# A change to a kernel

A Trainium2 kernel in Tile. Each change is traced through the code before it is run; then its result is given, and at the end why.

## The inputs

From the reference program:

~~~python
D_MODEL = 1024
BATCH = 1
SEQ = 512
DEPTH = 2
MOBA_HEAD_DIM = 128
MOBA_HEADS = D_MODEL // (2 * MOBA_HEAD_DIM)
MOBA_BLOCK = 256
MOBA_TOPK = 3
MOBA_QBLOCK = 32
GLA_DV = 128
GLA_HEADS = D_MODEL // (2 * GLA_DV)
GLA_DK = GLA_DV // 2
GLA_GATE_RANK = 16
GLA_GATE_NORM = 16.0
GLA_CHUNK = 64
GDN_DK = 128
GDN_DV = 128
GDN_HEADS = D_MODEL // GDN_DV
GDN_CONV = 4
GDN_CHUNK = 64
RPE_BUCKETS = 32
RPE_MAX_DIST = 2048
N_EXPERTS = 64
TOP_K = 6
N_GROUPS = 8
TOPK_GROUPS = 4
D_EXPERT = 256
D_SHARED = 256
ROUTED_SCALE = 2.5
MOE_BLOCK = 128
DEEPNORM_ALPHA = float((2 * DEPTH) ** 0.25)
DEEPNORM_BETA = float((8 * DEPTH) ** -0.25)
LN_EPS = 1e-5
NORM_EPS = 1e-6
N_EVEN = (DEPTH + 1) // 2
N_ODD = DEPTH // 2
MOBA_W = MOBA_HEADS * MOBA_HEAD_DIM
GLA_QK_W = GLA_HEADS * GLA_DK
GLA_V_W = GLA_HEADS * GLA_DV
EVEN_SPLITS = (MOBA_W, MOBA_W, MOBA_W, GLA_QK_W, GLA_QK_W, GLA_V_W, GLA_V_W, GLA_GATE_RANK)
EVEN_IN = sum(EVEN_SPLITS)
EVEN_MIX = MOBA_W + GLA_V_W
~~~

The reference program's inputs, by name, type and shape:

~~~text
x: float32 [1, 512, 1024]
c: float32 [1, 1024]
rpe_bias: float32 [32, 4]
ada_w: float32 [2, 1024, 6144]
ada_b: float32 [2, 6144]
ln_mix_g: float32 [2, 1024]
ln_mix_b: float32 [2, 1024]
ln_ffn_g: float32 [2, 1024]
ln_ffn_b: float32 [2, 1024]
ev_w_in: float32 [1, 1024, 3088]
ev_gk_w2: float32 [1, 16, 256]
ev_gk_b: float32 [1, 256]
ev_norm: float32 [1, 128]
ev_w_out: float32 [1, 1024, 1024]
od_w_in: float32 [1, 1024, 4112]
od_conv_w: float32 [1, 4, 3072]
od_a_log: float32 [1, 8]
od_dt_bias: float32 [1, 8]
od_norm: float32 [1, 128]
od_w_out: float32 [1, 1024, 1024]
moe_router_w: float32 [2, 1024, 64]
moe_router_b: float32 [2, 64]
moe_w_gate: float32 [2, 64, 1024, 256]
moe_w_up: float32 [2, 64, 1024, 256]
moe_w_down: float32 [2, 64, 256, 1024]
sh_w_gate: float32 [2, 1024, 256]
sh_w_up: float32 [2, 1024, 256]
sh_w_down: float32 [2, 256, 1024]
~~~

## The kernel

This version passes the check below. Parts that the changes do not touch are left out, as marked.

~~~python
import math
from contextlib import ExitStack
import numpy as np
import concourse.bass as bass
import concourse.tile as tile
from concourse import mybir
from concourse.bass import ds
F32 = mybir.dt.float32
FR = mybir.dt.float32r
BF = mybir.dt.bfloat16
I32 = mybir.dt.int32
AF = mybir.ActivationFunctionType
OP = mybir.AluOpType
PSUM = bass.MemoryType.PSUM
P = 128
D = 1024
KT = 8
S = 512
TT = 4
HD = 128
E = 64
# ... lines 22 to 33 stand in the diff
NORM_EPS = 1e-6
BIG = 1e30
TOP = 3e38
NT4 = 15
OOB = 4096.0
ALONE = SINGLE + FULL
def blocks():
    alone = [((k, 0, P),) for k in range(ALONE)]
    pairs, k = [], ALONE
    for n, w in WIDTHS:
# ... lines 44 to 52 stand in the diff
def const_array():
    i = np.arange(P)
    r, c = i[:, None], i[None, :]
    same = (r // 64) == (c // 64)
    cols = {
        "ident": r == c,
        "ones": np.ones((P, P)),
        "upper": r <= c,
        "lower": r > c,
        "supper": r < c,
        "u64": (r <= c) & same,
        "u64s": ((r <= c) & same) / 16.0,
        "l64s": ((r > c) & same) / 16.0,
        "mask_up": np.where(c >= r, 0.0, -BIG),
        "mask_lo": np.where(c < r, 0.0, BIG),
        "flip": r + c == P - 1,
        "iota": np.broadcast_to(c, (P, P)),
        "id16": (r % 16) == np.arange(16)[None, :],
        "mask32": ((r % 32) < 16) & (np.arange(32)[None, :] >= 16),
        "half0": (r % 32) < 16,
        "half1": (r % 32) >= 16,
        "part": np.broadcast_to(r, (P, 1)),
        "tile": np.broadcast_to(np.arange(TT) - 32.0, (P, TT)),
    }
    dist = np.arange(640) - 128
    d = np.maximum(dist, 0)
    large = 16 + np.floor(np.log(np.maximum(d, 16) / 16.0) / math.log(128.0) * 16 + 1e-9).astype(int)
    bucket = np.where(d < 16, d, np.minimum(large, 31))
    onehot = np.zeros((P, 640))
    onehot[bucket[dist >= 0], np.nonzero(dist >= 0)[0]] = 1.0
    onehot[32, dist < 0] = 1.0
    cols["onehot"] = onehot[:, ::-1]
    at, parts, n = {}, [], 0
    for k, v in cols.items():
        at[k] = (n, n + v.shape[1])
        n += v.shape[1]
        parts.append(np.asarray(v, np.float32))
    return np.ascontiguousarray(np.concatenate(parts, 1)), at
def side(*parts):
    live = [[s[0] if s else 0.0, 1.0 / n, k, g] for k, (g, n, *s) in enumerate(parts)]
    while live:
        p = min(live)
        if next(p[3], live) is live:
            live.remove(p)
        else:
            yield
        p[0] += p[1]
def merge(*parts):
    for _ in side(*parts):
        pass
class Kernel:
    def __init__(self, ctx, tc, d, tap=None, upto=99):
        self.ctx, self.tc, self.nc, self.d = ctx, tc, tc.nc, d
        self.tap = tap or (lambda *a: None)
        self.upto = upto
    def pool(self, name, bufs=1, ctx=None, **kw):
        return (ctx or self.ctx).enter_context(self.tc.tile_pool(name=name, bufs=bufs, reuse_waits="tile", **kw))
    def setup(self):
        nc, d = self.nc, self.d
        self.cp = self.pool("const")
        self.small = self.pool("small")
        self.ring = self.pool("ring")
        self.ws = self.pool("ws")
        self.x4 = self.pool("x4")
        self.ps = self.pool("ps", space=PSUM)
        self.fill_on = False
        _, at = const_array()
        n = at["onehot"][0]
        self.call = self.cp.tile([P, n], F32, name="call")
        c8 = self.cp.tile([P, KT], F32, name="c8")
        nc.scalar.dma_start(c8, d["c"].rearrange("b (p k) -> p (b k)", k=KT))
        nc.scalar.dma_start(self.call, d["consts"][:, :n])
        self.c = {k: self.call[:, a:b] for k, (a, b) in at.items() if b <= n}
        self.ident = self.c["ident"]
        self.cact = self.cp.tile([P, KT], F32, name="cact")
        nc.scalar.activation(self.cact, c8, AF.Silu)
        self.mhalf = self.cp.tile([P, 16], F32, name="mhalf")
        nc.vector.memset(self.mhalf, -0.5)
        self.lncol = self.cp.tile([P, 4, 2, KT], F32, name="lncol")
        self.abcol = self.cp.tile([P, 2, 6, KT], F32, name="abcol")
        self.mod = self.cp.tile([P, 2, 6, KT], F32, name="mod")
    def columns(self):
# ... lines 135 to 143 left out
        for k, n in enumerate(("ln_mix_g", "ln_mix_b", "ln_ffn_g", "ln_ffn_b")):
# ... lines 145 to 153 left out
        return self.ps.tile([P, n], dt, tag=tag, name="ps_" + tag, bufs=self.PB[tag])
# ... lines 155 to 158 left out
        return self.ring.tile([P, 2048], F32, tag="w", name="wslot", bufs=self.NRING)
# ... lines 160 to 164 left out
    def split(self, v, eng=None):
        nc = self.nc
        _, k, n = v.shape
        hi = self.ws.tile([P, k, n], FR, tag="whi", name="whi", bufs=2, padded_shape=[P, k, 2048 // k])
        lo = self.ws.tile([P, k, n], FR, tag="wlo", name="wlo", bufs=2, padded_shape=[P, k, 2048 // k])
# ... lines 170 to 172 left out
    def mm3(self, out, pairs):
        n = len(pairs)
        for i, ((ah, al), (bh, bl)) in enumerate(pairs):
# ... lines 176 to 183 left out
    def ada_slabs(self, l, g, pool, ends, slot=None, acc=None):
# ... lines 185 to 218 left out
    def rows_here(self, new, which, l):
        t = []
        for k in range(2):
            t.append(new("lnrow"))
            self.row(t[k], self.lncol[:, 2 * which + k, l, :])
        return t
    def rows_next(self, new, which, l, nxt):
# ... lines 226 to 233 left out
        for k in range(2):
            t.append(new("lnrow"))
# ... lines 236 to 279 left out
    def out_project(self, mixed, w_out, grow, xsrc, fill):
# ... lines 281 to 285 left out
        for t in range(TT):
# ... lines 287 to 289 left out
            self.x.append(x)
        for q in (0, 1, 2):
            ws = [self.split(self.slab(w_out, 256 * (q + k), 256)) for k in range(1 + q // 2)]
            fill()
            for t in range(TT):
                for k, w in enumerate(ws):
                    cs = slice(256 * (q + k), 256 * (q + k) + 256)
                    pt = self.ptile("mm")
# ... lines 298 to 301 left out
    def new_mixed(self):
        return [self.x4.tile([P, D], F32, tag="x", name="mixed", bufs=TT) for _ in range(TT)]
    def mixer0(self, hT, t4, fill):
# ... lines 305 to 316 left out
                pt = self.ptile("mm")
# ... lines 318 to 365 left out
                pt = self.ptile("mm")
# ... lines 367 to 372 left out
                pt = self.ptile("mm")
# ... lines 374 to 381 left out
        def gla():
            qe, ke, kn, eb = G["qe"], G["ke"], G["kn"], G["eb"]
            Sst = [new("Sst", [P, 8, P]) for _ in range(2)]
# ... lines 385 to 437 left out
                    pt = self.ptile("mm")
# ... lines 439 to 442 left out
        def biases():
# ... lines 444 to 447 left out
            tab = new("tab", [P, 1024])
            onehot = new("onehot", [P, 640])
            nc.scalar.dma_start(onehot, d["consts"][:, -640:])
            for a, b in ((0, 512), (512, 640)):
                pt = self.ptile("sm")
                nc.tensor.matmul(pt[:4, :b - a], rb, onehot[:33, a:b], start=True, stop=True)
                nc.vector.tensor_copy(tab[:4, a:b], pt[:4, :b - a])
            nc.scalar.dma_start(tabd, tab[:4, :640])
# ... lines 456 to 490 left out
        gv = [new("gv", [P, TT, 256]) for _ in range(2)]
# ... lines 492 to 495 left out
        next(gg)
# ... lines 497 to 507 left out
            pt = self.ptile("mm")
# ... lines 509 to 531 left out
        pt = self.ptile("mm")
# ... lines 533 to 556 left out
    def mixer1(self, hT, t4, st, gate, onorm, cr, hp):
# ... lines 558 to 566 left out
        pt = self.ptile("mm")
# ... lines 568 to 592 left out
        for k, n in enumerate(("upper", "lower", "ones")):
# ... lines 594 to 653 left out
                pt = self.ptile("mm")
# ... lines 655 to 658 left out
    def gdn_n(self, G, p):
# ... lines 660 to 666 left out
        for i, x in enumerate((kr, qr)):
# ... lines 668 to 683 left out
        for i, n in enumerate(("beta", "bg", "egl")):
# ... lines 685 to 690 left out
        for j in range(2):
# ... lines 692 to 704 left out
            dec.append((er, dt, dn))
# ... lines 706 to 718 left out
            pK, pQ = self.ptile("mm"), self.ptile("mm")
# ... lines 720 to 741 left out
            pt = self.ptile("mm")
# ... lines 743 to 757 left out
        M = 8
# ... lines 759 to 783 left out
        A, M, (T, V, Y) = p["A"], 8, p["inv"]
# ... lines 785 to 884 left out
    def route(self, l, hT, wp, M, w):
# ... lines 886 to 890 left out
        pt = self.ptile("mm")
# ... lines 892 to 938 left out
        place, placeb = self.places(M, wp)
# ... lines 940 to 946 left out
        ps = self.ptile("tr")
# ... lines 948 to 977 left out
    def share(self, M):
        nc = self.nc
        cnt, posm, k = M["count"], M["posm"], ALONE
        over = M["pool"].tile([P, TT, max(m for m, _ in WIDTHS)], F32, name="over")
# ... lines 982 to 992 left out
    def places(self, M, wp):
# ... lines 994 to 1002 left out
        nc.vector.tensor_scalar(key[:, :SINGLE], iota[:, :SINGLE], -1.0, 2048.0, op0=OP.mult, op1=OP.add)
# ... lines 1004 to 1019 left out
        nc.vector.tensor_copy(M["order"], pe[:1, :E])
# ... lines 1021 to 1026 left out
        ex, oh, nb = w[:L, :2 * E], w[:L, 2 * E:5 * E].rearrange("p (k e) -> p k e", e=E), w[:E, 5 * E:5 * E + 4]
# ... lines 1028 to 1052 left out
    def slots_of(self, M, pos, vals, places):
        nc, ohs = self.nc, []
        for j in places:
            oh = self.tab.tile([P, TT, P], BF, tag="oh", name="oh", bufs=2)
            for t in range(TT):
                nc.vector.tensor_scalar(oh[:, t], self.c["iota"], pos[:, t, j:j + 1], None, op0=OP.is_equal)
            ohs.append(oh)
# ... lines 1060 to 1062 left out
        for j, oh in zip(places, ohs):
            for t in range(TT):
                nc.tensor.matmul(o, oh[:, t], vals[:, t, j], start=(j == places[0] and t == 0),
                                 stop=(j == places[-1] and t == TT - 1))
        s = self.tab.tile([P, 5], F32, tag="sv", name="sv", bufs=2)
        nc.vector.tensor_copy(s, o)
        t1 = self.tab.tile([P, 3], F32, tag="t1", name="t1", bufs=8)
        idx = self.tab.tile([P, 1], I32, tag="idx", name="idx", bufs=8)
        a, wt, tok = t1[:, 0:1], t1[:, 1:2], t1[:, 2:3]
        nc.vector.scalar_tensor_tensor(a, s[:, 1:2], 128.0, s[:, 0:1], op0=OP.mult, op1=OP.add)
        nc.vector.tensor_scalar(idx, a, OOB, None, op0=OP.add)
        nc.vector.tensor_scalar(tok, a, OOB, None, op0=OP.add)
        nc.vector.tensor_scalar(wt, s[:, 2:3], s[:, 3:4], s[:, 4:5], op0=OP.add, op1=OP.add)
        yield idx, wt, tok
    def gather(self, M, idx, w, tok):
        xg = M["xg"][M["n"] % len(M["xg"])]
        M["n"] += 1
        self.nc.gpsimd.indirect_dma_start(out=xg, out_offset=None, in_=M["hd"],
                                          in_offset=bass.IndirectOffsetOnAxis(ap=idx, axis=0),
                                          bounds_check=S - 1, oob_is_err=False)
        return {"xg": xg, "wt": w, "tok": tok}
    def weight(self, M, l, e, j, slot=None):
        src, k = self.d[("moe_w_gate", "moe_w_up", "moe_w_down")[j]], (KT, KT, 2)[j]
        src = src[l, e] if isinstance(e, int) else src[l, ds(e, 1)].rearrange("o a b -> (o a) b")
        v = (self.eslot(M) if slot is None else slot).rearrange("p (k c) -> p k c", k=k)
        self.nc.sync.dma_start(v, src.rearrange("(p k) c -> p k c", k=k))
        return v
    def turn(self, M, G):
        nc = self.nc
        xT = G["xT"] = M["pool"].tile([P, KT, P], F32, tag="xT", name="xT", bufs=2)
        xv = G["xg"].rearrange("p (c k) -> p k c", k=KT)
        for g in range(2):
            pt = self.ptile("tr")
            for k in range(4):
                nc.tensor.transpose(pt[:, k * P:(k + 1) * P], xv[:, 4 * g + k, :], self.ident)
            nc.scalar.activation(xT[:, 4 * g:4 * g + 4], pt.rearrange("p (k c) -> p k c", k=4), AF.Copy)
    def widen(self, M, G):
        nc, xT = self.nc, G["xT"]
        pg = self.ptile("mm")
        h = G["h"] = M["pool"].tile([P, FE], F32, tag="hh", name="hh", bufs=2)
        for j in range(2):
            cs = slice(FE * j, FE * j + FE)
            for i in range(KT):
                for a, n, w in G["w"]:
                    nc.tensor.matmul(pg[a:a + n, cs], xT[:, i, a:a + n], w[j][:, i], start=(i == 0), stop=(i == KT - 1))
            if j == 0:
                nc.scalar.activation(h, pg[:, cs], AF.Silu)
                yield
            else:
                nc.vector.scalar_tensor_tensor(h, h, G["wt"], pg[:, cs], op0=OP.mult, op1=OP.mult)
    def turn_back(self, M, G):
        nc = self.nc
        pt = self.ptile("sm")
        hv = G["h"].rearrange("p (c k) -> p k c", k=2)
        for k in range(2):
            nc.tensor.transpose(pt[:, k * P:(k + 1) * P], hv[:, k, :], self.ident)
        G["hT"] = M["pool"].tile([P, 2, P], F32, tag="hT", name="hT", bufs=2)
        nc.vector.tensor_copy(G["hT"].rearrange("p k c -> p (k c)"), pt[:, :2 * P])
    def narrow(self, M, G):
        nc, hT, pool = self.nc, G["hT"], M["pool"]
        if "y" not in G:
            G["y"] = [pool.tile([P, D], FR, tag=n, name=n, bufs=2) for n in ("yh", "yl")]
            G["oh"] = pool.tile([P, TT, P], FR, tag="ohs", name="ohs", bufs=2)
        (yh, yl), oh = G["y"], G["oh"]
        for h in range(2):
            py = self.ptile("mm")
            cs = slice(512 * h, 512 * h + 512)
            for k in range(2):
                for a, n, w in G["w"]:
                    nc.tensor.matmul(py[a:a + n], hT[:, k, a:a + n], w[2][:, k, cs], start=(k == 0), stop=(k == 1))
            y = self.wk("y")
            nc.vector.tensor_mul(y, py, M["grow"][:, cs])
            nc.scalar.activation(yh[:, cs], y, AF.Copy)
            nc.vector.tensor_sub(yl[:, cs], y, yh[:, cs].bitcast(F32))
        for t in range(TT):
            nc.vector.tensor_scalar(oh[:, t], self.c["iota"], G["tok"], float(-P * t), op0=OP.subtract, op1=OP.is_equal)
    def combine(self, Gs, t, h):
        nc, cs = self.nc, slice(512 * h, 512 * h + 512)
        po = self.ptile("tr")
        for i, G in enumerate(Gs):
            for k, y in enumerate(G["y"]):
# ... lines 1144 to 1158 stand in the diff
        parts = [self.wk("sh") for _ in range(2)]
        def gate(t):
            pt = self.ptile("mm")
            self.project(pt[:, :FE], hT, t, wg)
            hh = wp.tile([P, FE], F32, tag="shh", name="shh", bufs=2)
            nc.scalar.activation(hh, pt[:, :FE], AF.Silu)
            return hh
        def up(t, hh):
            pt = self.ptile("mm")
            self.project(pt[:, :FE], hT, t, wu)
            nc.vector.tensor_mul(hh, hh, pt[:, :FE])
            pt = self.ptile("tr")
            hv = hh.rearrange("p (c k) -> p k c", k=2)
            for k in range(2):
                nc.tensor.transpose(pt[:, k * P:(k + 1) * P], hv[:, k, :], self.ident)
            nc.vector.tensor_copy(parts[t // 2][:, 256 * (t % 2):256 * (t % 2) + 256], pt[:, :256])
        for t in range(0, TT, 2):
            for u in [(t + k, gate(t + k)) for k in range(2)]:
                up(*u)
        return [p[:, 256 * k:256 * k + 256].rearrange("p (k c) -> p k c", k=2) for p in parts for k in range(2)]
    def shared_end(self, t, h, parts, wd):
        nc = self.nc
        cs = slice(512 * h, 512 * h + 512)
        py = self.ptile("mm")
        for k in range(2):
            nc.tensor.matmul(py, parts[t][:, k], wd[:, k, cs], start=(k == 0), stop=(k == 1))
        nc.vector.tensor_add(self.x[t][:, cs], py, self.x[t][:, cs])
    def moe_in(self, l, new, rows, here):
        nc, tc = self.nc, self.tc
        M = self.M = {"hd": tc.dram_tile([S, D], F32, name=f"hd{l}"), "n": 0}
        hT = self.new_hT()
        for t in range(TT):
            h = new("h")
            mv = self.ln_stats(self.x[t])
            self.ln_next(self.x[t], mv, rows, h)
            self.ln_shift(mv)
            self.ln_here(self.x[t], mv, here, nc.gpsimd, nc.gpsimd)
            self.tap(f"x1_{l}_{t}", self.x[t])
            nc.gpsimd.tensor_scalar(self.x[t], self.x[t], ALPHA, 0.0, op0=OP.mult, op1=OP.add)
            nc.scalar.dma_start(M["hd"][t * P:(t + 1) * P], h)
            self.put_hT(hT, t, h)
        return hT
    def moe(self, l, hT, nxt, pre=None):
        nc, pool, M = self.nc, self.tab, self.M
        M["posm"] = pool.tile([P, TT, E], F32, tag="posm", name="posm")
        tb = M["tb"] = pool.tile([P, 2 * D], BF, tag="tb", name="tb")
        n = TT * E
        M["vals"] = tb[:, :5 * n].rearrange("p (t e c) -> p t e c", t=TT, e=E)
        M["mb"] = tb[:, 6 * n:7 * n].rearrange("p (t e) -> p t e", t=TT)
        M["base"] = tb[:, 7 * n:7 * n + 2 * LANES].bitcast(F32)
        lists = pool.tile([P, 2 * E + LANES + 2], F32, tag="lists", name="lists")
        M["count"] = lists[:, E + LANES + 2:]
        M["order"], M["list"] = lists[0:1, :E].bitcast(I32), lists[0:1, E:E + LANES + 1].bitcast(I32)
        M["cnt"] = lists[:E, E + LANES + 1:E + LANES + 2]
        grow = M["grow"] = pool.tile([P, D], F32, tag="grow", name="grow")
        wd = M["wd"] = pool.tile([P, 2, D], F32, tag="wd", name="wd")
        M["xg"] = [pool.tile([P, D], F32, name=f"xg{k}") for k in range(NXG)]
        for t in M["xg"]:
            nc.gpsimd.memset(t, 0.0)
        W, G, at, nsl = [], [], [], [0]
        NB = len(BLOCKS)
        def slots():
            if nsl[0] < NB:
                g = self.slots_of(M, M["posm"], M["vals"], [x[0] for x in BLOCKS[nsl[0]]])
                nsl[0] += 1
                yield next(g)
                at.append(next(g))
            yield
# ... lines 1227 to 1241 stand in the diff
            wr = self.split(self.slab(self.d["moe_router_w"][l], 0, E))
            ws = [self.slab(self.d[n][l], 0, FE) for n in ("sh_w_gate", "sh_w_up")]
            self.route(l, hT, wp, M, wr)
            for b in range(SINGLE):
# ... lines 1246 to 1253 stand in the diff
            parts = self.shared(l, hT, wp, ws)
            self.tap(f"posm{l}", M["posm"])
        self.hes.close()
        with ExitStack() as es:
            M["pool"] = self.pool(f"exp{l}", ctx=es)
            todo, units = [], []
            for _ in range(NXG - SINGLE):
                merge((slots(), 2))
                ahead()
            merge((slots(), 2))
            for b in range(NB + 1):
# ... lines 1265 to 1271 stand in the diff
                    up = self.widen(M, G[b])
                    next(up)
                if b > 0:
                    self.turn_back(M, G[b - 1])
                if b + 1 < NB:
                    ahead()
                    self.turn(M, G[b + 1])
                for u in units[:4]:
                    u()
                if up:
                    next(up, None)
                next(sl, None)
                for u in units[4:]:
                    u()
                units = []
                if b > 0:
                    self.narrow(M, G[b - 1])
                    todo.append(G[b - 1])
                if b == NB - 2 and pre:
                    pre(False)
                if b == NB - 8:
                    wds = [wd[:, 1], wd[:, 0]]
                    new = lambda n: wds.pop()
                    M["rows"] = self.rows_here(new, 1, l) if nxt is None else self.rows_next(new, 1, l, nxt)
                if len(todo) == 2 or todo and b >= NB - 1:
                    units += [lambda g=todo, t=t, h=h: self.combine(g, t, h) for t in range(TT) for h in range(2)]
# ... lines 1298 to 1305 stand in the diff
                for u in units[2 * t:2 * t + 2]:
                    u()
            def stats(t):
                M["mv"].append(self.ln_stats(self.x[t]))
            mv = M["mv"]
            def norm(t, eng, eng2):
                x = self.x[t]
                nc.scalar.activation(x, x, AF.Identity, bias=mv[t][:, 3:4], scale=mv[t][:, 2:3])
                eng.tensor_mul(x, x, M["rows"][0])
                yield
                eng2.tensor_add(x, x, M["rows"][1])
                nc.sync.dma_start(self.d["out"][0][t * P:(t + 1) * P], x)
                yield
            with self.tc.manual_schedule(engines={mybir.EngineType.DVE, mybir.EngineType.Pool}):
                first = norm(0, nc.gpsimd, nc.gpsimd)
                for t in range(TT):
                    sums(t)
                    if nxt and t:
                        self.ln_next(self.x[t - 1], mv[t - 1], M["rows"], M["h"][t - 1])
                    stats(t)
                    if nxt and t == 0:
                        pre(True)
                    if not nxt and t:
                        self.ln_shift(mv[t - 1])
                        if t < 3:
                            next(first)
                if nxt:
                    self.ln_next(self.x[3], mv[3], M["rows"], M["h"][3])
                else:
                    merge((norm(1, nc.vector, nc.vector), 1))
                    merge((norm(2, nc.vector, nc.gpsimd), 1))
                    self.ln_shift(mv[3])
                    merge((norm(3, nc.vector, nc.vector), 1))
    def moe_end(self, l, xd, early):
        nc, M = self.nc, self.M
        hT = self.new_hT()
        for t in range(TT):
            self.put_hT(hT, t, M["h"][t])
            early(hT, t)
        r = self.tab.tile([P, 2048], F32, tag="w2", name="here", bufs=NW2)
        r = [r[:, D:], r[:, :D]]
        here = self.rows_here(lambda n: r.pop(), 1, l)
        for t in range(TT):
            eng = (nc.vector, nc.gpsimd)[t // 2]
            self.ln_shift(M["mv"][t])
            self.ln_here(self.x[t], M["mv"][t], here, eng, eng)
            nc.scalar.dma_start(xd[t * P:(t + 1) * P], self.x[t])
        return hT
    def extra(self, M, l):
        nc, tc, pool = self.nc, self.tc, M["pool"]
        n = nc.values_load(M["list"][0:1, 0:1], min_val=0, max_val=LANES)
        ws = [self.slot()] + [self.tab.tile([P, 2048], F32, tag="w2", name="xw", bufs=NW2) for _ in range(2)]
        y, oh = (self.ws.tile([P, 2048], FR, tag=n, name=n, bufs=2) for n in ("whi", "wlo"))
        with tc.For_i(0, n, 1) as i:
            q = nc.values_load(M["list"][0:1, ds(i + 1, 1)], min_val=0, max_val=E - 1)
            e = nc.values_load(M["order"][0:1, ds(q, 1)], min_val=0, max_val=E - 1)
            b = pool.tile([P, 1], F32, name="xb")
            pos = pool.tile([P, TT, 1], F32, name="xpos")
            vals = pool.tile([P, TT, 1, 5], BF, name="xvals")
            nc.vector.tensor_copy(b, M["base"][:, ds(i, 1)])
            nc.vector.tensor_copy(vals, M["vals"][:, :, ds(q, 1), :])
            nc.vector.tensor_scalar(pos, M["posm"][:, :, ds(q, 1)], b, None, op0=OP.subtract)
            G = self.gather(M, *list(self.slots_of(M, pos, vals, [0]))[1])
            G["w"] = [(0, P, [self.weight(M, l, e, j, ws[j]) for j in range(3)])]
            G["y"], G["oh"] = [y[:, :D], y[:, D:]], oh[:, :TT * P].rearrange("p (t s) -> p t s", t=TT)
            self.turn(M, G)
            for _ in self.widen(M, G):
                pass
            self.turn_back(M, G)
            self.narrow(M, G)
            for t in range(TT):
                for h in range(2):
                    self.combine([G], t, h)
    def start(self, hT, t4):
        nc, d = self.nc, self.d
        xT = [t4.tile([P, 2, S], F32, tag="t4", name="xT") for _ in range(4)]
        for t in range(TT):
            x = t4.tile([P, D], F32, tag="t4", name="x0")
            nc.scalar.dma_start(x, d["x"][0, t * P:(t + 1) * P])
            xv = x.rearrange("p (c k) -> p k c", k=KT)
# ... lines 1386 to 1424 left out
    def run(self):
# ... lines 1426 to 1430 left out
        with ExitStack() as es:
            t4 = self.pool("t40", bufs=NT4, ctx=es)
# ... lines 1433 to 1436 left out
            def fill(n=3):
                for _ in range(n):
# ... lines 1439 to 1447 left out
            while len(todo) > 2:
# ... lines 1449 to 1453 left out
            while todo or queue:
# ... lines 1455 to 1458 left out
        self.tab = self.pool("tab0", ctx=tes)
        wg = []
        def pre(last):
            if last:
                wg[0] = self.split(wg[0], nc.gpsimd)
            else:
                wg.append(self.slab(d["od_w_in"][0], 3072, 256))
# ... lines 1466 to 1475 left out
        for k, n in enumerate(("od_a_log", "od_dt_bias")):
# ... lines 1477 to 1479 left out
            pt = self.ptile("mm")
# ... lines 1481 to 1486 left out
        with ExitStack() as es:
            t4 = self.pool("t41", ctx=es)
            mixed = self.mixer1(hT, t4, self.pool("gdn", ctx=es), gate, onorm, cr, hp)
# ... lines 1490 to 1501 left out
        self.tab = self.pool("tab1")
# ... lines 1503 to 1527 left out
~~~

## The check

Each version is built for the chip and then run in the instruction-level simulator with its race detector on. The run must end, and the outputs must be finite and agree with the reference within bounds. A version can fail by a data race, a semaphore race, a deadlock, NaN or inf, wrong values, a read of memory that it has not written, or a refusal by the build. The simulator fills memory that was never written with NaN and refuses most reads of bytes that still belong to an earlier tile. Tile gives a tile its slot at its first write; tiles of one tag take their slots in the order in which the code first writes them, while other ready work may be reordered; a deadlock over slots is found when the kernel is built.

## Change 1, to the kernel above

~~~diff
--- before.py
+++ after.py
@@ -22,12 +22,17 @@
 TOPK = 6
 FE = 256
 CAP = 128
-SINGLE = 2
+SINGLE = 3
 NXG = 3
-FULL = 6
+FULL = 5
 WIDTHS = ((12, 96), (16, 64))
 NW2 = 4
-NX = 2
+NW3 = 1
+NX = 1
+EARLY = 8
+LEAD = 3
+FIRST = 4
+EVERY = 5
 LANES = 64
 ALPHA = float(4 ** 0.25)
 LN_EPS = 1e-5
@@ -44,9 +49,9 @@
         pairs += [((k + 2 * j, 0, w), (k + 2 * j + 1, w, P - w)) for j in range(n)]
         k += 2 * n
     out = alone[:SINGLE]
-    for j, a in enumerate(alone[SINGLE:] + [None]):
-        m = len(pairs) // (FULL + 1)
-        out += pairs[j * m:(j + 1) * m] + [a] if a else pairs[j * m:]
+    for j, a in enumerate(alone[SINGLE:]):
+        pairs.insert(FIRST + j * EVERY, a)
+    out += pairs
     return out
 BLOCKS = blocks()
 SPE = (mybir.EngineType.SP,)
@@ -1144,15 +1149,18 @@
                 nc.tensor.matmul(po, G["oh"][:, t], y[:, cs], start=(i + k == 0), stop=(i == len(Gs) - 1 and k == 1))
         nc.vector.tensor_add(self.x[t][:, cs], self.x[t][:, cs], po)
     def eslot(self, M):
-        k = M["w"] = (M.get("w", -1) + 1) % (3 + NW2 + 4 + NX)
+        k = M["w"] = (M.get("w", -1) + 1) % (3 + NW2 + NW3 + 4 + NX)
         if k < 3:
             return self.slot()
         if k < 3 + NW2:
             return self.tab.tile([P, 2048], F32, tag="w2", name="wslot2", bufs=NW2)
+        k -= NW3
+        if k < 3 + NW2:
+            return self.tab.tile([P, 2048], F32, tag="w3", name="wslot3", bufs=NW3)
         if k < 7 + NW2:
             tag = ("whi", "wlo")[(k - NW2) % 2]
             return self.ws.tile([P, 2048], FR, tag=tag, name=tag, bufs=2).bitcast(F32)
-        return M["pool"].tile([P, 2048], F32, tag="wx", name="wslot3", bufs=NX)
+        return M["pool"].tile([P, 2048], F32, tag="wx", name="wslot4", bufs=NX)
     def shared(self, l, hT, wp, ws):
         nc = self.nc
         wg, wu = self.split(ws[0]), self.split(ws[1])
@@ -1227,15 +1235,22 @@
         def ahead():
             if at:
                 G.append(self.gather(M, *at.pop(0)))
-        def fetch():
-            if len(W) == NB:
-                return
-            b = BLOCKS[len(W)]
-            es = [i if i < SINGLE else nc.values_load(
-                M["order"][:, i:i + 1], engines=SPE, min_val=0, max_val=E - 1,
-                skip_runtime_bounds_check_because="the places are a permutation of the experts") for i, _, _ in b]
-            w = [[self.weight(M, l, e, j) for e in es] for j in range(3)]
-            W.append([(a, n, [w[j][k] for j in range(3)]) for k, (_, a, n) in enumerate(b)])
+        def loads():
+            for b in BLOCKS:
+                es = [i if i < SINGLE else nc.values_load(
+                    M["order"][:, i:i + 1], engines=SPE, min_val=0, max_val=E - 1,
+                    skip_runtime_bounds_check_because="the places are a permutation of the experts") for i, _, _ in b]
+                w = [[] for _ in es]
+                W.append([(a, n, x) for (_, a, n), x in zip(b, w)])
+                for j in range(3):
+                    for e, x in zip(es, w):
+                        x.append(self.weight(M, l, e, j))
+                        yield
+        load, started = loads(), [0]
+        def fetch(n):
+            while started[0] < n:
+                next(load)
+                started[0] += 1
         with ExitStack() as es:
             wp = M["pool"] = self.pool(f"moe{l}", ctx=es)
             self.row(grow, self.mod[:, l, 5])
@@ -1246,8 +1261,7 @@
                 merge((slots(), 2))
                 ahead()
             self.share(M)
-            fetch()
-            fetch()
+            fetch(EARLY)
             nc.sync.dma_start(wd, self.d["sh_w_down"][l].rearrange("(p k) c -> p k c", k=2))
             for k in range(2):
                 nc.gpsimd.tensor_mul(wd[:, k], wd[:, k], grow)
@@ -1265,7 +1279,7 @@
                 up, sl = None, slots()
                 next(sl)
                 if b < NB:
-                    fetch()
+                    fetch(sum(3 * len(x) for x in BLOCKS[:b + LEAD]))
                     if b == 0:
                         self.turn(M, G[0])
                     G[b]["w"] = W[b]
@@ -1298,8 +1312,8 @@
                     todo = []
                 if b == 4:
                     self.route_extra(M)
-                if 4 <= b < 20 and b % 2 == 0:
-                    self.shared_end((b - 4) // 4, b // 2 % 2, parts, wd)
+                if 8 <= b < 24 and b % 2 == 0:
+                    self.shared_end((b - 8) // 4, b // 2 % 2, parts, wd)
             self.extra(M, l)
             M["h"], M["mv"] = M["xg"] + [M["tb"].bitcast(F32)], []
             def sums(t):
~~~

### Trace

1. The diff, hunk by hunk.
 - Constants: SINGLE 2→3, FULL 6→5, NX 2→1. New: NW3=1, EARLY=8, LEAD=3, FIRST=4, EVERY=5.
 - `blocks()`: the five remaining full blocks are inserted among the pairs.
 - `eslot`: modulus gains NW3; new tag "w3" in `self.tab`; "wx" drops to one buffer.
 - `fetch()` becomes `fetch(n)` over a generator of single loads on the SP queue.
 - The early call becomes `fetch(EARLY)`.
 - In the loop the target is `sum(3 * len(x) for x in BLOCKS[:b + LEAD])`.
 - `shared_end` moves from b=4..18 to b=8..22.

2. Block list. ALONE = 3+5 = 8, as before (2+6). `pairs` has 12+16 = 28 entries over places 8..63. Inserts at 4, 9, 14, 19, 24 all lie inside the growing list, which ends at 33. NB = 3+33 = 36, and the old count was 2+28+6 = 36. Places 0..7 plus 56 paired places make 64, each once. Blocks 0, 1, 2 are full, 3..6 are pairs, and 7 is place 3. The last block, 35, is a pair.

3. Is place 2 really expert 2, since `i if i < SINGLE` now skips the order table? `key[:, :SINGLE]` is set to 2048 - i, so it follows SINGLE and covers index 2. The rest of the sort is left out; the printed key line uses the same constant.

4. Slots computed before `share(M)`. The loop `for b in range(SINGLE)` now runs three trips, so block 2's `slots_of` is traced ahead of `share`. Could it read positions that `share` still alters? `share` starts with `k = ALONE`, that is place 8, and block 2 is place 2. The first pair, block 3, gets its slots in the `merge((slots(), 2))` of the second scope, after `share`. The old block 2 was a pair, but now it is not.

5. Gather count. Three gathers occur in the first scope and `range(NXG - SINGLE)` is empty; one more `slots()` leaves `at` with one entry. Before, two gathers plus one gave the same state: G of length 3, `at` of length 1, nsl of 4. At b, `ahead()` gathers block b+3 into xg[b % 3], whose earlier reader `turn(M, G[b])` is traced before it. All three xg tiles are memset on gpsimd before any gather, so skipped rows are not unwritten bytes.

6. `eslot` by hand, modulus 3+4+1+4+1 = 13.
 - k=0..2: ring. k=3..6: w2.
 - k=7: fails `k < 7`, becomes 6, passes the second `k < 7`: w3.
 - k=8: becomes 7, tag index (7-4)%2 = 1: wlo. k=9: whi, k=10: wlo, k=11: whi.
 - k=12: becomes 11, not < 11: wx.
 `M["w"]` was stored before the subtraction, so the counter is not damaged. Each tag appears per turn exactly as often as its share of buffers (3 ring, 4 w2, 1 w3, 2 whi, 2 wlo, 1 wx), so load L has a slot at the latest once load L-13 and the tag's earlier loads are freed. The old modulus was also 13.

7. Early loads. `fetch(8)` makes loads 0..7: three ring, four w2, one w3. None touches whi or wlo, which `shared` still needs for its two splits, and none reaches wx, so no weight is placed in the `moe` pool that closes. Ring loads 0..2 follow the router and shared slabs as in the old six. The added loads use w2's fourth buffer and a fresh w3 buffer. The later `wd` DMA on SP therefore meets no new wait from a printed line.

8. Partly filled block. After eight loads W has three entries, and W[2] holds only gate and up. Is W[2] used incomplete? `W.append` stores the list x itself, and later `x.append` extends that list. At b=0 the target is 9, which adds down of block 2 into wlo. `widen(G[2])` comes at b=2, so `w[2]` exists long before `narrow`.

9. Generator totals. b=1: target 15 (block 3, with its two `values_load`). b=2: 21. b=5: block 7, three loads. b=33: all 36 blocks, 3·(8+56) = 192. Each yield follows one load, so 192 calls of `next` never meet the end. At b=34, 35 the slice clamps and the loop does nothing. M["order"] is copied in `places`, called by `route`, before any `values_load`.

10. Slot deadlock. A load for block b+2 is traced before `widen(b)`. Two pair blocks take 12 loads, fewer than 13, so the tile that must be freed at worst belongs to block b or earlier. At b=2, load 15 takes load 2's slot (down of block 0, read in `narrow(0)` at b=1) and load 20 takes load 7's (up of block 2, read by `widen(2)`). Pair steady state: the last load needs at worst the down weight of block b, freed by `narrow(b)` at step b+1. None of those readers needs the weights of block b+2. Full blocks only push the reused tile further back. No cycle appears.

11. `pre(False)` at b=34 takes a ring slot after load 191 is traced at b=33, the same order as before. `extra` takes one ring slot, two w2 and whi/wlo, with explicit slots, so w3 and wx are not involved.

12. `shared_end`: b=8 gives (0,0), 10 (0,1), 12 (1,0), 14 (1,1), 16 (2,0), 18 (2,1), 20 (3,0), 22 (3,1). All eight halves occur once. `wd` is handed to the row tiles at b = NB-8 = 28, after b=22. `parts` comes from `wk("sh")`; its definition is left out, and the printed readers stop at 22.

13. PSUM and shapes. Start partitions remain 0, 96 or 64 and widths 128, 96, 32 or 64. `turn`, `widen` and `narrow` are untouched; accumulation groups per half are the same. The pairing of `todo` depends on NB only, so yh/yl and `ohs` with two buffers see the same rhythm.

14. Space. In the expert phase w3 adds 2048·4 = 8 KiB and wx loses 8 KiB: equal. In the router phase and in `moe_end` the tab pool is 8 KiB larger with no offset shown. The const, ring, ws, x4 and mixer totals are left out, so the sum against the about 208 KiB that the Trainium skill's SBUF page calls usable cannot be formed.

15. Weighing. No certain fault was met. The riskiest new access is block 2's slot and gather before `share`; `posm, k = M["count"], M["posm"], ALONE` limits `share` to places from 8 up. The incomplete W[2] closes by the target of 9 at b=0. What stays open is the 8 KiB in the router phase, which would be a build refusal. The forecast is a pass.

Verdict before the run: it passes the check (chance of passing: 82 in 100).

### Result

The version passed the check.

## Why change 1 passed

A near version deadlocked:

~~~text
DeadlockException: Deadlock detected!
Tile wlo_3260 (needed by I-3262, InstTensorTensor from kernel.py::172) is waiting for a slot of tag 'wlo' (without tag= or offset=, a tile's tag is its name) of pool 'ws' (bufs=2); all of that tag's slots are held by wlo_3250, wlo_3256.
Tile wslot_3238 (needed by I-3239, InstDMACopy from kernel.py::1089) is waiting for a slot of tag 'w' of pool 'ring' (bufs=3); all of that tag's slots are held by wslot_2965, wslot_3234, wslot_3236.
Tile ps_mm_3406 (needed by I-3407, InstMatmult from kernel.py::177) is waiting for a slot of tag 'mm' of pool 'ps' (bufs=3); all of that tag's slots are held by ps_mm_3319, ps_mm_3349, ps_mm_3379.
[cut]
~~~

From that version to this one (the hunks that bear on the fault; 2 others are left out):

~~~diff
--- before.py
+++ after.py
@@ -30,4 +30,8 @@
 NW3 = 1
 NX = 1
+EARLY = 8
+LEAD = 3
+FIRST = 4
+EVERY = 5
 LANES = 64
 ALPHA = float(4 ** 0.25)
@@ -1232,13 +1236,20 @@
             if at:
                 G.append(self.gather(M, *at.pop(0)))
-        def fetch():
-            if len(W) == NB:
-                return
-            b = BLOCKS[len(W)]
-            es = [i if i < SINGLE else nc.values_load(
-                M["order"][:, i:i + 1], engines=SPE, min_val=0, max_val=E - 1,
-                skip_runtime_bounds_check_because="the places are a permutation of the experts") for i, _, _ in b]
-            w = [[self.weight(M, l, e, j) for e in es] for j in range(3)]
-            W.append([(a, n, [w[j][k] for j in range(3)]) for k, (_, a, n) in enumerate(b)])
+        def loads():
+            for b in BLOCKS:
+                es = [i if i < SINGLE else nc.values_load(
+                    M["order"][:, i:i + 1], engines=SPE, min_val=0, max_val=E - 1,
+                    skip_runtime_bounds_check_because="the places are a permutation of the experts") for i, _, _ in b]
+                w = [[] for _ in es]
+                W.append([(a, n, x) for (_, a, n), x in zip(b, w)])
+                for j in range(3):
+                    for e, x in zip(es, w):
+                        x.append(self.weight(M, l, e, j))
+                        yield
+        load, started = loads(), [0]
+        def fetch(n):
+            while started[0] < n:
+                next(load)
+                started[0] += 1
         with ExitStack() as es:
             wp = M["pool"] = self.pool(f"moe{l}", ctx=es)
@@ -1251,6 +1262,5 @@
                 ahead()
             self.share(M)
-            for _ in range(SINGLE):
-                fetch()
+            fetch(EARLY)
             nc.sync.dma_start(wd, self.d["sh_w_down"][l].rearrange("(p k) c -> p k c", k=2))
             for k in range(2):
@@ -1270,5 +1280,5 @@
                 next(sl)
                 if b < NB:
-                    fetch()
+                    fetch(sum(3 * len(x) for x in BLOCKS[:b + LEAD]))
                     if b == 0:
                         self.turn(M, G[0])
~~~

The easiest place to break was the boundary of the early loads. `fetch(EARLY)` stops after loads 0 to 7: three ring, four `w2`, one `w3`. Load 8, block 2's down weight, maps through `eslot` to `wlo`. It now comes at b=0, after both splits in `shared`.

The near version ran `for _ in range(SINGLE): fetch()` there: three full blocks, nine loads. Tile numbers step by two from wslot_3234 (load 0), which makes wlo_3250 load 8. Then wlo_3256 is likely the split of `wg`, and wlo_3260 that of `wu`. Two `wlo` buffers cannot hold three.

wlo_3250 is freed only by `narrow` of block 2. Its `mm` tiles come after those of `shared`, whose `up` needs the missing split, so the cycle closes. wslot_3238 (load 2) fits too: wslot_2965 is likely the `sh_w_up` slab, held until that same split. How the three `mm` tiles are held is not shown.

The deciding rule, from the message and the stated check: a tag's slots go in code order of first writes. The deadlock was found at build, so nothing reached a chip.

The trace in hindsight. The forecast was right. Step 7 decided it: "None touches whi or wlo, which `shared` still needs for its two splits"; recounted, loads 0 to 7 end at `w3`, and step 8 places load 8 at b=0. The step did not spell out that a ninth early load would close a cycle, and step 15 ranked block 2's gather as riskier than this boundary. The pass settles step 14's 8 KiB doubt for the build. Steps 3, 12 and 14 leaned on left-out lines (the sort, `wk`, the pool totals).

To carry over. When weight prefetches borrow slots of a tag that later code still needs, count which load first lands on that tag and check that it is traced after those users, if its release depends on work behind them.
